# A change to a kernel

A Trainium2 kernel in raw Bass. Each change is traced through the code before it is run; then its result is given, and at the end why.

## The inputs

From the reference program:

~~~python
D_MODEL = 1024
BATCH = 1
SEQ = 256
DEPTH = 2
HEAD_DIM = 64
BRANCH_WIDTH = D_MODEL
N_BRANCH = 3
SSM_INNER = BRANCH_WIDTH
SSM_HEAD_DIM = 64
SSM_HEADS = SSM_INNER // SSM_HEAD_DIM
SSM_GROUPS = 4
SSM_HEADS_PER_GROUP = SSM_HEADS // SSM_GROUPS
SSM_STATE = 128
SSM_CONV_DIM = SSM_INNER + 2 * SSM_GROUPS * SSM_STATE
CONV_WIDTH = 4
SSD_CHUNK = 128
SWA_HEADS = BRANCH_WIDTH // HEAD_DIM
SWA_KV_HEADS = 4
SWA_GROUP = SWA_HEADS // SWA_KV_HEADS
SWA_WINDOW = 128
SWA_BLOCK = 128
FOX_HEADS = BRANCH_WIDTH // HEAD_DIM
FOX_BLOCK = 128
ROPE_THETA = 10000.0
NORM_EPS = 1e-6
IN_SIZES = (SSM_CONV_DIM, SSM_INNER, SSM_HEADS,
            SWA_HEADS * HEAD_DIM, SWA_KV_HEADS * HEAD_DIM, SWA_KV_HEADS * HEAD_DIM, BRANCH_WIDTH,
            FOX_HEADS * HEAD_DIM, FOX_HEADS * HEAD_DIM, FOX_HEADS * HEAD_DIM, FOX_HEADS, BRANCH_WIDTH,
            N_BRANCH * D_MODEL)
N_IN = sum(IN_SIZES)
DEPTH_2 = 1
MEM_LEN = 256
SSM_WIDTH = 512
SSM_GROUP = 16
SSM_STATE_2 = 64
def setup_inputs(seed=0):
    out = dict(first_inputs(seed))
    for name, value in second_inputs(seed + 1).items():
        if name != "x":
            out[name + "_2"] = value
    return out
def setup_inputs(seed=0):
    import zlib
    import numpy as np
    out = dict(_drawn_inputs(seed))
    spreads = {}
    factors = {'sinks': 3.731,
     'g_mem_2': 8.0,
     'lam_re_2': 64.0,
     'log_dt_2': 173.504,
     'c_im_2': 28.816,
     'g_q_2': 26.126,
     'g_k_2': 35.378,
     'g_qm_2': 6.594,
     'g_km_2': 7.961,
     'b_group_2': 52.976,
     'b_expert_2': 36.951,
     'lam_im_2': 8.0,
     'b_re_2': 8.0,
     'b_im_2': 8.0,
     'c_re_2': 8.0,
     'w_glu_2': 4.385,
     'g_ffn_2': 6.909}
    for name, (base, spread) in spreads.items():
        noise = np.random.default_rng([zlib.crc32(name.encode()), seed]).standard_normal(out[name].shape)
        drawn = base * np.exp(spread * noise) if base else spread * noise
        out[name] = __import__('jax').numpy.asarray(drawn.astype(out[name].dtype))
    for name, factor in factors.items():
        out[name] = (out[name] * factor).astype(out[name].dtype)
    return out
~~~

## The kernel

This version passes the check below. Parts that the changes do not touch are left out, as marked.

~~~python
from contextlib import ExitStack
from dataclasses import dataclass
import itertools
import numpy as np
import concourse.bass as bass
from concourse import mybir
F32 = mybir.dt.float32
F32R = mybir.dt.float32r
BF16 = mybir.dt.bfloat16
I32 = mybir.dt.int32
ALU = mybir.AluOpType
ACT = mybir.ActivationFunctionType
AX = mybir.AxisListType.X
ADD, SUB, MUL, MAX, MIN = ALU.add, ALU.subtract, ALU.mult, ALU.max, ALU.min
P = 128
D = 1024
S = 256
T = S // P
# ... lines 19 to 27 left out
CH = 512
# ... lines 29 to 40 left out
SG, SH, SN = 32, 16, 64
ST = SG * SN // P
# ... lines 43 to 50 stand in the diff
SLOT_QUARTERS = SLOTS // 256
LAST_START = [SLOTS - (P // 2 if paired else P) for paired in PAIRED]
UNITS_OF = 12
N_UNITS = UNITS_OF * BLOCKS
RING, LOOK = 8, 6
# ... lines 56 to 82 left out
def braid(main, **sides):
    for side, pieces in BRAID:
        next(sides[side])
        for _ in range(pieces):
# ... lines 87 to 100 left out
class Own:
# ... lines 102 to 104 left out
    def did(self, inst, sem=None, value=None):
        sem = self.sem if sem is None else sem
        if value is None:
            value = self.n.get(sem.name, 0) + 1
        self.n[sem.name] = value
        inst.then_inc(sem, 1)
        self.last = (sem, value)
# ... lines 112 to 152 left out
def build(nc, d, out):
    ctx = ExitStack()
    with ctx:
# ... lines 156 to 159 left out
        def over_tile(name, cols, tile, skip=0, dt=F32R):
            return nc.alloc_sbuf_tensor_at(name, [P, cols], dt, offset=starts[tile] + 4 * skip)
# ... lines 162 to 164 left out
        in_ident, in_consts, in_cols, in_rows, in_mem, in_pos = (sem("in_" + n) for n in ("ident", "consts", "cols", "rows", "mem", "pos"))
# ... lines 166 to 173 left out
        full = [sem(f"full{i}") for i in range(8)]
# ... lines 175 to 188 left out
        in_moe = [sem(f"in_moe{i}") for i in range(6)]
# ... lines 190 to 195 left out
        consts = sb("consts", 1280)
# ... lines 197 to 201 left out
        R = [sb(f"r{i}", T * D) for i in range(11)]
        w_raw = sb("w_raw", 6 * PK * CH)
        w_halves = [(sb(f"w_hi{i}", PK * CH, F32R), sb(f"w_lo{i}", PK * CH, F32R)) for i in range(4)]
        bias_rows = [sb(f"bias{i}", CH) for i in range(2)]
# ... lines 206 to 208 left out
        scratch = [sb(f"scratch{i}", CH) for i in range(4)]
# ... lines 210 to 213 left out
        selmask = sb("selected_mask", T * S, BF16)
        bank_all = ctx.enter_context(nc.psum_tensor("bank", [P, 8 * CH], F32))
        banks = [bank_all[:, i * CH:(i + 1) * CH] for i in range(8)]
        ident, upto, ones_gt = consts[:, 0:128], consts[:, 128:256], consts[:, 256:512]
        ones, above = consts[:, 256:384], consts[:, 384:512]
# ... lines 219 to 274 left out
        def split(tag, src, pair, n_k, ready=None, heads=None, col0=None, whole=False):
            scaled_splits[0] += col0 is not None and not whole
            return Split(tag, src, pair, n_k, ready, heads, col0, scaled_splits[0], whole)
        def cols_of(tag, w, c0, n, dst3, dcol, kind="plain", scale=None, lhs=hT, whole=False):
            got = []
            for o in range(0, n, CH):
                m = min(CH, n - o)
                got.append(Chunk((tag, o // CH), lhs, w[:, c0 + o:c0 + o + m], KD, m, kind,
                                 dst=lambda t, o=o, m=m: dst3[:, t, dcol + o:dcol + o + m], scale=scale, whole=whole))
            return got
        def mix_of(tag, y3, n_k, wg, wp, bias, first, lhs=None, **ready):
            whole = n_k < KD
            yk = lhs if lhs is not None else (y_all[:, 0:n_k, :],) if whole else tuple(a[:, 0:n_k, :] for a in yT)
            hk = (h_all,) if whole else hT
            sp = None if y3 is None else split(tag, y3, yk, n_k, whole=whole, **ready)
            got = []
            for i, n0 in enumerate(range(0, D, CH)):
                got.append(Chunk((tag, "gate", i), hk, wg[:, n0:n0 + CH], KD, CH, "gate", bias=None if bias is None else bias[:, n0:n0 + CH],
                                 split=sp if i == 0 else None, whole=whole))
                got.append(Chunk((tag, "branch", i), yk, wp[:, n0:n0 + CH], n_k, CH, "branch", first=first, needs=sp,
                                 dst=lambda t, n0=n0: m3[:, t, n0:n0 + CH], whole=whole))
            return got
        def out_of(tag, w, ready, whole=False, scale=None):
# ... lines 298 to 329 left out
        for l in range(LAYERS):
# ... lines 331 to 334 left out
            thin = Chunk(("narrow", l), hT, d["w_narrow"][l], KD, NARROW, "turned", dst=scratch[0][0:NARROW, 0:S], pk=KD)
# ... lines 336 to 348 left out
            L.append(e)
# ... lines 350 to 368 left out
        def gate_place(tag):
            if tag == "dsa":
                return lambda n, t: scratch[2 * n + t][:, :]
            tile = R[{"mem": 7, "ssm": 5}[tag]]
            return lambda n, t: tile[:, (2 * n + t) * CH:(2 * n + t + 1) * CH]
        def mix2(i, tag, y3, wup, lhs=None, first=False, **ready):
            yk, place = (y_all[:, 0:4, :],) if lhs is None else lhs, gate_place(tag)
            sp = None if y3 is None else split((tag, 2), y3, yk, 4, whole=True, **ready)
# ... lines 377 to 389 left out
        pieces = []
        def add_pieces(c):
            if c.pk == KD:
                pieces.append((c.src.rearrange("p (k n) -> p k n", k=KD), c.n, KD))
                return
            for k0 in range(0, c.n_k, PK):
                pieces.append((c.src[k0 * P:(k0 + PK) * P, :].rearrange("(k p) n -> p k n", p=P), c.n, PK))
# ... lines 397 to 402 left out
        n_halved = len(pieces)
# ... lines 404 to 406 left out
        def first_unit(x):
            return 0 if x == 0 else UNITS_OF * x - 4
        def units_in(x):
            return 8 if x == 0 else UNITS_OF if x < BLOCKS else 4
        def step_of(u):
            return (0, u) if u < 8 else (1 + (u - 8) // UNITS_OF, (u - 8) % UNITS_OF)
        def whole_unit(u):
            x, i = step_of(u)
            return PAIRED[x - 1] and x > 0 and i in ((8, 9) if x < BLOCKS else (0, 1))
        halved_units = [u for u in range(N_UNITS) if not whole_unit(u)]
        halved_before = list(itertools.accumulate((not whole_unit(u) for u in range(N_UNITS)), initial=0))
# ... lines 418 to 421 left out
            return hi[:, c:c + D], lo[:, c:c + D]
        def halves_due(u):
# ... lines 424 to 433 stand in the diff
        windows = [tuple(by_k(over_tile(f"window_{n}{i}", KD * P, *window_at[n, i])[:, :], KD) for n in ("hi", "lo")) for i in range(2)]
        def stationary(x):
# ... lines 436 to 448 left out
        slots = over_tile("slots", T * SLOTS, "scratch0")[:, :].rearrange("p (t s) -> p t s", t=T)
        router = by_k(R[1][:, 0:KD * (NGRP + EXP)], KD)
# ... lines 451 to 458 stand in the diff
        position = bias_rows[1][:, 240:244]
# ... lines 460 to 466 stand in the diff
        start_i = bias_rows[1][:, 384:384 + BLOCKS].bitcast(I32)
        row_i = bias_rows[1][:, 424:424 + BLOCKS].bitcast(I32)
        unit_row, lane, index_row = consts[:, 1088:1216], consts[:, 1267:1268], consts[:, 1218:1250]
        counting, stacked = consts[:, CH:2 * CH], consts[:, CH:CH + P // 2]
# ... lines 471 to 473 left out
        def halves(n):
            hi, lo = w_halves[n % 4]
            _, cols, k = pieces[n]
            return tuple(a[:, 0:k * cols].rearrange("p (k n) -> p k n", k=k) for a in (hi, lo))
        def raw_of(n):
            c = (n % 6) * PK * CH
            _, cols, k = pieces[n]
            return w_raw[:, c:c + k * cols].rearrange("p (k n) -> p k n", k=k)
        acc, used_at, last_pv = {}, {}, {}
# ... lines 483 to 492 left out
        def tensor_program(e):
# ... lines 494 to 507 left out
            def transposes(key, blocks, width=4, first=0):
                for g, b0 in enumerate(range(0, len(blocks), width), first):
# ... lines 510 to 512 left out
                    done.then_inc(full[b], 1)
            def blocks_of(y3, n_k):
                return [y3[:, t, k * P:(k + 1) * P] for t in range(T) for k in range(n_k)]
            def do_split(s):
                if s.ready is not None and not s.by_columns:
                    e.wait_ge(*s.ready)
                w = width_of(s)
                for g, _, k in groups_of(s):
                    t = g % T if s.by_columns else g * w // s.n_k
                    if s.heads is not None:
# ... lines 523 to 528 left out
            def await_split(s, group=None):
                if group is not None:
                    await_drained(("split", s.tag, group))
                elif s.col0 is None or s.whole:
# ... lines 533 to 550 left out
            def used(n, inst):
                inst.then_inc(w_used, 1)
                n_used[0] += 1
                used_at[n] = (w_used, n_used[0])
            def dense(chunks):
                for c in chunks:
                    if c.split is not None:
                        do_split(c.split)
                    by_columns = c.needs is not None and c.needs.by_columns
                    if c.needs is not None:
                        await_split(c.needs, 1 if by_columns else None)
                    if c.out == "turned":
# ... lines 563 to 566 left out
                        done.then_inc(full[b], 1)
                        used_at[n] = (full[b], acc[(c.name, 0)][1])
                        yield
                        continue
                    if c.whole:
                        mine = []
                        for i in range(T * c.n_k // PK):
# ... lines 574 to 576 left out
                            if t == 0:
                                mine.append(whole_piece())
# ... lines 579 to 584 left out
                            if k0 + PK == c.n_k:
                                done.then_inc(full[b], 1)
                                used_at[n] = (full[b], acc[(c.name, t)][1])
                            elif t == T - 1:
# ... lines 589 to 593 left out
                    if c.bias is not None:
                        slot = n_bias[0] % 2
                        n_bias[0] += 1
                        e.wait_ge(in_bias[slot], 16 * ((n_bias[0] + 1) // 2))
                        for t, (b, bank) in enumerate(got):
                            done = e.matmul(bank[:, 0:c.n], inverse[:, t * P:(t + 1) * P], bias_halves[slot][:, 0:c.n], start=True, stop=False)
                        done.then_inc(bias_used, 1)
                    for k0 in range(0, c.n_k, c.pk):
                        if c.halved is not None and k0 in (0, 4):
# ... lines 603 to 607 left out
                        for t, (b, bank) in enumerate(got):
                            for k in range(PK):
                                kk = k0 + k
                                done = product(bank[:, 0:c.n], tuple(a[:, kk, t * P:(t + 1) * P] for a in c.lhs), (hi[:, k, :], lo[:, k, :]),
                                               kk == 0 and c.bias is None, kk == c.n_k - 1)
                            if ends:
                                done.then_inc(full[b], 1)
# ... lines 615 to 619 left out
            def attention(tag, units, heads, dv, keys_of, products, rest, v_of, p_buf, pT_buf):
                per_bank = min(CH // dv, heads)
                filled = {}
                for i in range(len(units) + 2):
                    if i < len(units):
# ... lines 625 to 630 left out
                        for j in range(2):
                            last[j].then_inc(full[got[j][0]], 1)
                    if 1 <= i <= len(units):
# ... lines 634 to 641 left out
                        done.then_inc(full[b], 1)
                    if i >= 2:
# ... lines 644 to 647 left out
                        for j in range(2):
# ... lines 649 to 660 left out
                            if filled[g] == per_bank:
                                done.then_inc(full[b], 1)
                    yield
            def mamba(l):
                for half in range(2):
                    await_drained((((f"xbc{half}", l), 1), 1))
                    transposes(("raw", l, half), blocks_of(xbc[half], KD))
                    if half == 0:
# ... lines 669 to 672 left out
                        done.then_inc(full[b], 1)
# ... lines 674 to 683 left out
                e.matmul(bank[:, 16:32], upto, adt[:, 1, :], start=True, stop=True).then_inc(full[b], 1)
# ... lines 685 to 687 left out
                for g in range(0, GROUPS, 2):
# ... lines 689 to 691 left out
                    done.then_inc(full[b], 1)
                yield
                for t in range(T):
# ... lines 695 to 697 left out
                    done.then_inc(full[b], 1)
                yield
                todo = [(t, g) for t in range(T) for g in range(GROUPS)]
                for n in range(len(todo) + 1):
                    if n < len(todo):
# ... lines 703 to 707 left out
                        done.then_inc(full[b], 1)
                    if n >= 1:
# ... lines 710 to 719 left out
                        done.then_inc(full[b], 1)
# ... lines 721 to 743 left out
            def forget(l):
# ... lines 745 to 752 left out
                done.then_inc(full[b], 1)
# ... lines 754 to 800 left out
            def sparse():
# ... lines 802 to 806 left out
                for t in range(T):
                    for par in range(2):
# ... lines 809 to 812 left out
                        done.then_inc(full[b], 1)
# ... lines 814 to 818 left out
                def masks(h, t, dst):
                    return e.matmul(dst, idbf[:, :], selmask[:, t * S:(t + 1) * S], start=False, stop=True)
# ... lines 821 to 833 left out
            def ssm():
# ... lines 835 to 837 left out
                def inputs(u):
                    k, j2 = divmod(u, 2)
                    e.wait_ge(in_b[k % 2], 32 * (k // 2 + 1))
                    for w in range(2):
# ... lines 842 to 844 left out
                        done.then_inc(full[b], 1)
                def outputs(k):
# ... lines 847 to 853 left out
                    done.then_inc(full[b], 1)
# ... lines 855 to 867 left out
                for k in range(0, 4, 2):
# ... lines 869 to 872 left out
                    done.then_inc(full[b], 1)
# ... lines 874 to 878 left out
            def route_quarter(q):
# ... lines 880 to 886 left out
                if q == 3:
                    done.then_inc(full[b], 1)
# ... lines 889 to 899 left out
            def moe():
                gate_up, down, turned, chosen_banks, misc = Banks([0, 1]), Banks([2, 3]), Banks([4]), Banks([5, 6]), Banks([7])
                route_quarter(2)
                turn_quarter(3)
                route_quarter(3)
# ... lines 905 to 917 stand in the diff
                def select(q, f, ring=chosen_banks):
                    i, half = divmod(f, 2)
# ... lines 920 to 924 left out
                    done.then_inc(full[b], 1)
                def turn_hidden(x):
# ... lines 927 to 939 left out
                    done.then_inc(full[b], 1)
# ... lines 941 to 947 left out
                for x in range(BLOCKS + 1):
                    for i in range(units_in(x)):
                        u = first_unit(x) + i
# ... lines 951 to 960 left out
                        if i == units_in(x) - 4 and x:
                            await_drained(("hid", x - 1))
# ... lines 963 to 969 stand in the diff
                        else:
# ... lines 971 to 981 left out
                            else:
                                k = i % 4
                                for n, (b, bank) in enumerate(got):
# ... lines 985 to 990 left out
                                    done = product(bank[:, :], tuple(a[:, k * P:(k + 1) * P] for a in hid_t[(x - 1) % 2]),
# ... lines 992 to 998 stand in the diff
            for l in range(LAYERS):
# ... lines 1000 to 1019 left out
        def vector_program(v):
# ... lines 1021 to 1023 left out
            def await_full(key):
                b, n = acc[key]
                v.wait_ge(full[b], n)
# ... lines 1027 to 1032 left out
            def ts(out_, a, s1, s2, op0, op1=None, sem=None, value=None):
                o.did(v.tensor_scalar(out_, a, s1, s2, op0) if op1 is None else v.tensor_scalar(out_, a, s1, s2, op0, op1), sem, value)
            def stt(out_, a, s1, b, op0, op1, sem=None, value=None):
                o.did(v.scalar_tensor_tensor(out_, a, s1, b, op0, op1), sem, value)
            def rsqrt(r, x, scale, tmp, by=None):
                var, guess = (var_made, rs_guess) if by is None else by
                ts(x, x, scale, EPS, MUL, ADD, var)
                v.wait_ge(guess, nx(guess))
                for _ in range(1 if by is None else 2):
# ... lines 1042 to 1060 left out
            def split_half(s, half):
                for j in range(T):
# ... lines 1063 to 1066 left out
                    tt(by_k(scratch[2 + j][:, :], 4), by_k(bank[:, :], 4), bc(small_cols[:, s.col0 + 4 * half:s.col0 + 4 * half + 4], P), MUL, drained[b], n)
                for j in range(T):
                    hi, lo = (a[:, 4 * half:4 * half + 4, j * P:(j + 1) * P] for a in s.pair)
                    v.wait_ge(half_made, nx(half_made))
                    tt(lo, by_k(scratch[2 + j][:, :], 4), hi.bitcast(F32), SUB, split_made)
# ... lines 1072 to 1083 left out
            def do_split(s):
                groups = list(groups_of(s))
                w = width_of(s)
                if s.whole:
                    for g, (dst,), k in groups if s.col0 is not None else ():
# ... lines 1089 to 1091 left out
                if s.col0 is None:
# ... lines 1093 to 1097 left out
                for g in range(len(groups) + 1):
                    if g < len(groups):
# ... lines 1100 to 1103 left out
                        tt(by_k(scratch[2 + g % 2][:, 0:w * P], w), by_k(bank[:, 0:w * P], w), bc(small_cols[:, s.col0 + k:s.col0 + k + w], P), MUL, drained[b], n)
                    if g:
                        hi, lo = groups[g - 1][1]
                        v.wait_ge(half_made, nx(half_made))
                        tt(lo, by_k(scratch[2 + (g - 1) % 2][:, 0:w * P], w), hi.bitcast(F32), SUB, split_made)
            def evict(c, tiles):
                for t in tiles if c.out != "turned" else ():
                    if c.out == "silu":
                        e_t = scratch[n_silu[0] % 2]
# ... lines 1113 to 1116 left out
                    elif c.out == "branch" and c.whole:
# ... lines 1118 to 1126 left out
                    elif c.out == "branch":
                        await_drained(((c.name[0], "gate", c.name[2]), t))
                        b, n, bank = await_full((c.name, t))
                        if c.first:
                            stt(c.dst(t), scratch[2 + t][:, :], 1.0, bank[:, :], ADD, MUL, drained[b], n)
                        else:
                            stt(scratch[2 + t][:, :], scratch[2 + t][:, :], 1.0, bank[:, :], ADD, MUL, drained[b], n)
                            o.prev()
                            tt(c.dst(t), c.dst(t), scratch[2 + t][:, :], ADD, merged_ready)
                    elif c.out == "residual":
# ... lines 1137 to 1142 left out
            def feed(upto):
                while n_fed[0] <= min(upto, n_halved - 1):
# ... lines 1145 to 1180 left out
            def mamba(l):
# ... lines 1182 to 1184 left out
                offset = small_cols[:, col["conv_b"]:col["conv_b"] + 16]
# ... lines 1186 to 1466 left out
            def sparse():
# ... lines 1468 to 1504 left out
                for t in range(T):
# ... lines 1506 to 1536 left out
                    ts(selmask[:, t * S:(t + 1) * S], isc, -1.0, -NEG, ADD, MUL, sel_ready)
# ... lines 1538 to 1634 left out
            def first_of_highest(x, m, top, hot, key):
                order = consts[:, 1056:1056 + m].unsqueeze(1).to_broadcast([P, T, m])
# ... lines 1637 to 1646 left out
            def low_half(n):
                v.wait_ge(m_hi, n + 1)
                hi, lo = unit_halves(n)
                tt(lo, unit_raw(halved_units[n]), hi.bitcast(F32), SUB, m_lo)
# ... lines 1651 to 1655 left out
            def bridge():
                yield
# ... lines 1658 to 1663 stand in the diff
                gain_quarter(1)
                yield
                gain_quarter(2)
                yield
            def route():
# ... lines 1669 to 1696 left out
                over_groups(second, h2)
                tt(hot1, hot1, hot2, ADD)
                o.prev()
                over_groups(chosen, h1)
# ... lines 1701 to 1707 stand in the diff
                stt(key, total, 64.0, key, MUL, ADD)
                stt(key_col, total_col, 64.0, lane[0:EXP, :], MUL, ADD)
# ... lines 1710 to 1718 left out
                for i, col in enumerate((lane[0:EXP, :], count_col)):
                    ts(order_cols[:, EXP + i * BLOCKS:EXP + (i + 1) * BLOCKS], block_rank[0:EXP, :], rank_col, col, ALU.is_equal, MUL, order_in)
# ... lines 1721 to 1727 stand in the diff
                o.prev()
                tt(tok(place), tok(bank[:, 0:T * EXP]), offset.unsqueeze(1).to_broadcast([P, T, EXP]), ADD, drained[b], n)
                tt(count_all, by_rank[:, EXP + BLOCKS:EXP + 2 * BLOCKS], block_skip, SUB)
                tt(offset_all, by_rank[:, EXP + 2 * BLOCKS:EXP + 3 * BLOCKS], block_skip, ADD, drained[bo], no)
                o.prev()
                tt(placed, both, place.unsqueeze(1).to_broadcast([P, 2, T * EXP]), MUL)
# ... lines 1734 to 1746 left out
            def starts():
                tt(start_f, offset_all, block_last, MIN)
                o.prev()
                o.did(v.tensor_copy(start_i, start_f), starts_ready)
                tt(before, offset_all, start_f, SUB)
                o.prev()
                tt(beyond, before, count_all, ADD)
# ... lines 1754 to 1761 left out
            def low_quarter(q):
                half, t = QUARTERS[q]
                dst, src = quarter_of(q)
                v.wait_ge(ht_hi_made, q + 1)
                stt(dst[1], src, row_r[:, t:t + 1], dst[0].bitcast(F32), MUL, SUB, ht_lo_made)
# ... lines 1767 to 1785 left out
            def move_window(x):
# ... lines 1787 to 1790 left out
                start = v.value_load(start_i[0:1, x:x + 1], min_val=0, max_val=LAST_START[x])
                if x >= 2:
                    v.wait_ge(m_used, first_unit(x - 2) + 8)
                v.tensor_copy(window_parts(x)[1], xs[1][:, :, bass.DynSlice(start, SLOTS - LAST_START[x])]).then_inc(window_lo, 1)
            def moe():
# ... lines 1796 to 1822 stand in the diff
                            v.wait_ge(drained[bg], ng)
                            bu, nu = acc[("up", y)]
                            v.wait_ge(m_used, first_unit(y) + 8)
# ... lines 1826 to 1829 left out
                        if x and i == (3 if x < BLOCKS else 0):
# ... lines 1831 to 1833 left out
                            if PAIRED[x - 1]:
                                whole, part = hid_whole[(x - 1) % 2], hid_part[(x - 1) % 2]
                                o.did(v.tensor_tensor(whole, gate_t[(x - 1) % 2], bank[:, FF // 2:FF], MUL), drained[b], n)
# ... lines 1837 to 1842 stand in the diff
                            tt(part[1], whole[:, P:2 * P], part[0].bitcast(F32), SUB, hid_halves)
# ... lines 1844 to 1850 stand in the diff
                            move_window(x + 1)
                        if (x, i) == (1, 5):
# ... lines 1853 to 1863 left out
            def first(l):
# ... lines 1865 to 1871 left out
                if l == 0:
                    v.wait_ge(in_ident, 16)
                    v.wait_ge(in_consts, 16)
                    o.did(v.tensor_copy(maskbf[:, 0:3 * P], consts[:, 512:896]))
                    o.did(v.tensor_copy(picks[:, :], consts[:, 1250:1267]))
# ... lines 1877 to 1910 left out
        def scalar_program(a):
# ... lines 1912 to 1915 left out
            def await_full(key):
                b, n = acc[key]
                a.wait_ge(full[b], n)
# ... lines 1919 to 1922 left out
            def feed(upto):
                while n_fed[0] <= min(upto, n_halved - 1):
# ... lines 1925 to 1927 left out
                    if n >= 4:
                        a.wait_ge(*used_at[n - 4])
# ... lines 1930 to 1945 left out
            def split_half(s, half):
                for j in range(T):
                    await_drained(("split", s.tag, 2 * half + j))
                    a.copy(s.pair[0][:, 4 * half:4 * half + 4, j * P:(j + 1) * P], by_k(scratch[2 + j][:, :], 4)).then_inc(half_made, 1)
            def do_split(s):
                w = width_of(s)
                if s.whole:
                    for g, (dst,), k in groups_of(s) if s.col0 is None else ():
                        b, bank = await_full(("split", s.tag, g))
                        if s.scale is None:
# ... lines 1956 to 1959 left out
                for g, (hi, lo), k in groups_of(s):
                    if s.col0 is None:
                        b, bank = await_full(("split", s.tag, g))
                        a.copy(hi, by_k(bank[:, 0:w * P], w)).then_inc(half_made, 1)
                    else:
                        await_drained(("split", s.tag, g))
                        a.copy(hi, by_k(scratch[2 + g % 2][:, 0:w * P], w)).then_inc(half_made, 1)
            def evict(c, tiles):
# ... lines 1968 to 1973 left out
                for t in tiles:
                    if c.out == "plain":
# ... lines 1976 to 1978 left out
                        else:
                            by = row_r if c.scale is None else row_q
                            a.mul(c.dst(t), bank[:, 0:c.n], by[:, t:t + 1]).then_inc(drained[b], 1)
                    elif c.out == "silu":
# ... lines 1983 to 1985 left out
                        a.activation(scratch[len(silus) % 2][:, 0:c.n], bank[:, 0:c.n], ACT.Tanh, scale=row_h[:, t:t + 1]).then_inc(tanh_made, 1)
                        silus.append((c.name, t))
                    elif c.out == "gate" and c.whole:
                        b, bank = await_full((c.name, t))
                        a.activation(c.dst(t), bank[:, :], ACT.Tanh, scale=0.5).then_inc(drained[b], 1)
                    elif c.out == "gate":
                        if gate_free[t] is not None:
                            a.wait_ge(*gate_free[t])
                        if t == 0 and c.split is not None and c.split.col0 is not None and not c.split.whole:
                            a.wait_ge(split_made, 4 * c.split.order)
                        b, bank = await_full((c.name, t))
                        a.activation(scratch[2 + t][:, :], bank[:, :], ACT.Tanh, scale=row_h[:, t:t + 1]).then_inc(drained[b], 1)
# ... lines 1998 to 2183 left out
            def move_window(x):
# ... lines 2185 to 2188 left out
                start = a.value_load(start_i[0:1, x:x + 1], min_val=0, max_val=LAST_START[x])
                if x >= 2:
                    a.wait_ge(m_used, first_unit(x - 2) + 8)
# ... lines 2192 to 2198 stand in the diff
                    await_full(("router",))
                a.copy(unit_halves(n)[0], unit_raw(u)).then_inc(m_hi, 1)
# ... lines 2201 to 2223 left out
            def moe():
                square_quarter(3).then_inc(squares_summed, 1)
                a.wait_ge(token_factor, 1)
# ... lines 2227 to 2234 stand in the diff
                    for i in range(units_in(x)):
                        u = first_unit(x) + i
# ... lines 2237 to 2250 left out
                        for n in halves_due(u):
                            high_half(n)
                        if x and PAIRED[x - 1] and i == (4 if x < BLOCKS else 0):
                            await_drained(("hid", x - 1))
                            a.copy(hid_part[(x - 1) % 2][0], hid_whole[(x - 1) % 2][:, P:2 * P]).then_inc(hid_product, 1)
# ... lines 2256 to 2262 stand in the diff
                            move_window(x + 1)
                        if x < BLOCKS and i == 5:
                            b, n = acc[("gate", x)]
                            a.wait_ge(m_used, first_unit(x) + 4)
# ... lines 2267 to 2325 left out
        def pool_program(g):
# ... lines 2327 to 2340 left out
            def gate_biases(upto):
                every = [c for l in range(LAYERS) for c in L[l]["forget"] + L[l]["last"] if c.bias is not None]
                for c in every[n_bias[0]:upto]:
# ... lines 2344 to 2348 left out
            def scale_quarter(k):
                c0, c1 = quarter_mats(k)[2:4]
                tmc = [r[:, :].rearrange("p (i c) -> p i c", i=4) for r in bias_rows]
# ... lines 2352 to 2364 left out
            def braided():
                g.wait_ge(bias_used, sum(c.bias is not None for e in L for c in e["forget"] + e["last"]))
# ... lines 2367 to 2393 left out
            for l in range(LAYERS):
                per = len([c for c in L[l]["forget"] + L[l]["last"] if c.bias is not None])
# ... lines 2396 to 2405 left out
        def sync_program(s):
            n_piece, n_fed = [0], [0]
            def feed(upto):
                while n_fed[0] <= min(upto, len(pieces) - 1):
                    n = n_fed[0]
                    n_fed[0] += 1
                    if n >= 6 + n_halved:
                        s.wait_ge(*used_at[n - 6])
                    elif n >= 6:
                        s.wait_ge(w_lo, n - 5)
                    s.dma_start(raw_of(n), pieces[n][0]).then_inc(in_raw[n % 6], 16)
# ... lines 2417 to 2445 left out
            def ssm():
                yield
                for u in range(8):
                    if u in (1, 3):
                        for w in range(2):
                            b, n = acc[("bu", u // 2, 1, w)]
                            s.wait_ge(full[b], n)
                        load_b(u // 2 + 2)
                    if u in (3, 5):
                        b, n = acc[("ys", (u - 3) // 2)]
                        s.wait_ge(full[b], n)
# ... lines 2457 to 2467 left out
            s.dma_start(ident, d["consts"][:, 0:P]).then_inc(in_ident, 16)
# ... lines 2469 to 2472 left out
            s.dma_start(consts[:, P:1280], d["consts"][:, P:1280]).then_inc(in_consts, 16)
# ... lines 2474 to 2487 left out
            s.wait_ge(full[b], n)
# ... lines 2489 to 2491 left out
                load_b(k)
                load_c(k)
# ... lines 2494 to 2511 stand in the diff
                wr = R[1][:, 0:KD * n_r].rearrange("p (k n) -> p k n", k=KD)
# ... lines 2513 to 2516 left out
                s.dma_start(counting, d["consts"][:, 1280:1280 + CH]).then_inc(in_counting, 16)
                s.dma_start(bias_rows[0][:, 0:3 * BLOCKS], d["consts"][:, 1280 + CH:1280 + CH + 3 * BLOCKS]).then_inc(in_blocks, 16)
                b, n = acc[("split", ("mem", 2), 1)]
                s.wait_ge(full[b], n)
# ... lines 2521 to 2533 stand in the diff
            s.wait_ge(stored, 16 * T)
def shape_constants():
# ... lines 2536 to 2559 left out
    c[:, 1280 + CH:] = BLOCK_RANK + BLOCK_SKIP + LAST_START
    return c
def kernel(**inputs):
# ... lines 2563 to 2568 left out
    def add(v):
        c0 = sum(x.shape[1] for x in cols)
        cols.append(v.reshape(-1, P).T)
        return c0
    for l in range(LAYERS):
# ... lines 2574 to 2576 left out
        at.append(e)
    e = {n: add(a[n + "_2"][0]) for n in ("g_mem", "g_mix", "g_ffn", "lam_re", "lam_im", "d_skip")}
    e["log_dt"] = add(np.repeat(a["log_dt_2"][0], SN))
    at.append(e)
    rows, rat = [], []
    def addr(v):
        r0 = sum(len(x) for x in rows)
        rows.append(v.reshape(-1))
        return r0
    for l in range(LAYERS):
        rat.append(addr(a["dt_bias"][l]))
# ... lines 2588 to 2592 left out
    rat.append(e)
# ... lines 2594 to 2603 left out
    arrays = {"x": a["x"][0], "w_in": a["w_in"], "w_proj": a["w_proj"], "w_out": a["w_out"],
              "consts": shape_constants(), "cols": np.concatenate(cols, 1), "rows": np.concatenate(rows)[None, :],
# ... lines 2606 to 2612 left out
    for n in ("w_mem_kv", "w_glu", "w_up_ssm", "w_up_dsa", "w_up_mem", "w_group", "w_expert", "w_gate", "w_up", "w_down"):
        arrays[n] = a[n + "_2"][0]
    feed, d = {}, {}
    for n, v in arrays.items():
        v = np.ascontiguousarray(v)
        feed["in_" + n] = v
        d[n] = nc.dram_tensor("in_" + n, v.shape, mybir.dt.from_np(v.dtype), kind="ExternalInput").ap()
    d["cols_at"], d["rows_at"] = at, rat
    d["gate_rows"] = nc.dram_tensor("gate_rows", (3, LAYERS * 3 * D), F32R, kind="Internal").ap()
    d["y_rows"] = nc.dram_tensor("y_rows", (2 * S, D), F32, kind="Internal").ap()
    out = nc.dram_tensor("out_x", (S, D), F32, kind="ExternalOutput").ap()
# ... lines 2624 to 2626 left out
~~~

## The check

Each version is built for the chip and then run in the instruction-level simulator with its race detector on. The run must end, and the outputs must be finite and agree with the reference within bounds. A version can fail by a data race, a semaphore race, a deadlock, NaN or inf, wrong values, a read of memory that it has not written, or a refusal by the build. The simulator fills memory that was never written with NaN and refuses most reads of bytes that still belong to an earlier tile.

## Change 1, to the kernel above

~~~diff
--- before.py
+++ after.py
@@ -43,8 +43,8 @@
 TOPK = min(256, S // 4)
 EXP, FF = 32, 512
 NGRP, EPG = 4, 8
-BLOCK_RANK = [0, 0, 1, 1, 2, 2] + list(range(3, EXP))
-BLOCK_SKIP = [0, P, 0, P, 0, P] + [0] * (EXP - 3)
+BLOCK_RANK = [0, 0, 1, 1, 2, 3, 4, 5, 6, 2] + list(range(7, EXP))
+BLOCK_SKIP = [0, P, 0, P, 0, 0, 0, 0, 0, P] + [0] * (EXP - 7)
 BLOCKS = len(BLOCK_RANK)
 PAIRED = [min(S, 2 * S // (r + 1)) - skip <= P // 2 for r, skip in zip(BLOCK_RANK, BLOCK_SKIP)]
 SLOTS = 2 * S
@@ -424,10 +424,13 @@
             return range(*(min(halved_before[u + i] + LOOK, len(halved_units)) for i in range(2)))
         def slot_of(i):
             return R[8 + i][:, :] if i < 3 else w_raw[:, (i - 3) * 2 * D:(i - 2) * 2 * D]
+        def load_of(u):
+            x, i = step_of(u)
+            return (i // 2, x) if x < BLOCKS and i < 8 else (4 + i % 4 // 2, x - 1)
         def unit_raw(u):
-            return slot_of((u // 2) % 6)[:, (u % 2) * D:(u % 2 + 1) * D]
+            return slot_of(load_of(u)[0])[:, (u % 2) * D:(u % 2 + 1) * D]
         def fill_steps(x):
-            return (3, 4, 5, 6, 7) if x == 0 else (1, 3, 5) if x == 1 else ()
+            return (6, 7) if x == 0 else (0, 1, 2, 3, 4, 5) if x == 1 else ()
         ht = [tok(over_tile(f"ht_{n}", T * D, f"r{2 + i}")[:, :]) for i, n in enumerate(("hi", "lo"))]
         xs = tuple(by_k(over_tile(f"xs_{n}", KD * SLOTS, f"r{4 + 2 * j}")[:, :], KD) for j, n in enumerate(("hi", "lo")))
         window_at = {("hi", 0): ("r2", 0), ("lo", 0): ("r2", D), ("hi", 1): ("scratch2", 0), ("lo", 1): ("r0", D)}
@@ -451,8 +454,10 @@
         gain_row = R[1][:, D:2 * D]
         block_rank, block_skip, block_last = (bias_rows[0][:, i * BLOCKS:(i + 1) * BLOCKS] for i in range(3))
         count, offset = bias_rows[0][:, 108:140], bias_rows[0][:, 140:172]
-        chosen, second = (bias_rows[0][:, 240 + 64 * i:304 + 64 * i] for i in range(2))
-        both = bias_rows[0][:, 240:368].rearrange("p (c e) -> p c e", c=2)
+        chosen_bf = nc.alloc_sbuf_tensor_at("chosen", [P, 2 * T * EXP], BF16, offset=starts["bias0"] + 4 * 240)
+        chosen, second = (chosen_bf[:, i * T * EXP:(i + 1) * T * EXP] for i in range(2))
+        upto_bf, ones_bf = selmask[:, 0:P], selmask[:, P:2 * P]
+        both = chosen_bf[:, :].rearrange("p (c e) -> p c e", c=2)
         place = bias_rows[0][:, 368:432]
         key = bias_rows[0][:, 432:464]
         placed = bias_rows[1][:, 112:240].rearrange("p (c e) -> p c e", c=2)
@@ -460,7 +465,7 @@
         start_f, before, beyond = (bias_rows[1][:, 248 + 36 * i:248 + 36 * i + BLOCKS] for i in range(3))
         key_col, rank_col, count_col, offset_col = (bias_rows[1][0:EXP, 460 + i:461 + i] for i in range(4))
         expert_i = bias_rows[1][:, 464:464 + BLOCKS].bitcast(I32)
-        offset_all, count_all = (scratch[2][:, 224 + 36 * i:224 + 36 * i + BLOCKS] for i in range(2))
+        offset_all, count_all = (bias_rows[0][:, c:c + BLOCKS] for c in (304, 172))
         order_cols = scratch[2][0:EXP, 0:EXP + 3 * BLOCKS]
         ahead, ahead_count = scratch[2][0:EXP, 160:192], scratch[2][0:EXP, 192:224]
         position_i = bias_rows[1][:, 376:380].bitcast(I32)
@@ -905,13 +910,13 @@
                 e.wait_ge(mask_ready, 1)
                 b, bank = take(misc, ("count",))
                 m0, m1 = chosen[:, 0:EXP], chosen[:, EXP:2 * EXP]
-                e.matmul(bank[:, 0:EXP], upto, m0, start=True, stop=True)
-                e.matmul(bank[:, EXP:2 * EXP], ones, m0, start=True, stop=False)
-                e.matmul(bank[:, EXP:2 * EXP], upto, m1, start=False, stop=True)
-                e.matmul(bank[:, 2 * EXP:3 * EXP], ones, m0, start=True, stop=False)
-                e.matmul(bank[:, 2 * EXP:3 * EXP], ones, m1, start=False, stop=True)
-                e.matmul(bank[0:EXP, 3 * EXP:3 * EXP + 1], m0, ones[:, 0:1], start=True, stop=False)
-                e.matmul(bank[0:EXP, 3 * EXP:3 * EXP + 1], m1, ones[:, 0:1], start=False, stop=True).then_inc(full[b], 1)
+                e.matmul(bank[:, 0:EXP], upto_bf, m0, start=True, stop=True)
+                e.matmul(bank[:, EXP:2 * EXP], ones_bf, m0, start=True, stop=False)
+                e.matmul(bank[:, EXP:2 * EXP], upto_bf, m1, start=False, stop=True)
+                e.matmul(bank[:, 2 * EXP:3 * EXP], ones_bf, m0, start=True, stop=False)
+                e.matmul(bank[:, 2 * EXP:3 * EXP], ones_bf, m1, start=False, stop=True)
+                e.matmul(bank[0:EXP, 3 * EXP:3 * EXP + 1], m0, ones_bf[:, 0:1], start=True, stop=False)
+                e.matmul(bank[0:EXP, 3 * EXP:3 * EXP + 1], m1, ones_bf[:, 0:1], start=False, stop=True).then_inc(full[b], 1)
                 e.wait_ge(order_in, 4)
                 b, bank = take(turned, ("order",))
                 e.matmul(bank[:, 0:EXP + 3 * BLOCKS], ones[0:EXP, :], order_cols, start=True, stop=True).then_inc(full[b], 1)
@@ -963,7 +968,7 @@
                             got = [take(down, ("down", x - 1, n)) for n in range(2)]
                         if whole_unit(u):
                             k, raw = i % 4, unit_raw(u)
-                            e.wait_ge(in_moe[(u // 2) % 6], 16 * (u // 12 + 1))
+                            e.wait_ge(in_moe[load_of(u)[0]], 16 * (load_of(u)[1] + 1))
                             for n, (b, bank) in enumerate(got):
                                 done = e.matmul(bank[0:P // 2, :], hid_whole[(x - 1) % 2][:, k * P // 2:(k + 1) * P // 2],
                                                 raw[:, n * CH:(n + 1) * CH], start=k == 0, stop=k == 3)
@@ -992,7 +997,7 @@
                                                    (hi[:, n * CH:(n + 1) * CH], lo[:, n * CH:(n + 1) * CH]), k == 0, k == 3)
                         done.then_inc(m_used, 1)
                         if i in fill_steps(x):
-                            f = 5 * x + fill_steps(x).index(i)
+                            f = 2 * x + fill_steps(x).index(i)
                             if f == 0:
                                 e.wait_ge(slots_ready, 2)
                             select(1, f)
@@ -1658,6 +1663,7 @@
                 v.wait_ge(in_router, 32)
                 g_ffn = small_cols[:, COLS2["g_ffn"]:COLS2["g_ffn"] + KD]
                 tt(router, router, bc(g_ffn, NGRP + EXP), MUL, router_ready)
+                o.did(v.tensor_copy(selmask[:, 0:2 * P], consts[:, P:3 * P]))
                 yield
                 v.wait_ge(in_gain, 16)
                 gain_quarter(0)
@@ -1701,7 +1707,6 @@
                 o.prev()
                 o.did(v.tensor_copy(key, index_row), mask_ready)
                 low_quarter(0)
-                low_quarter(1)
                 v.wait_ge(in_blocks, 16)
                 b, n, bank = await_full(("count",))
                 total, total_col = bank[:, T * EXP:(T + 1) * EXP], bank[0:EXP, 3 * EXP:3 * EXP + 1]
@@ -1721,7 +1726,7 @@
                 o.prev()
                 ts(order_cols[:, 0:EXP], ident[0:EXP, 0:EXP], offset_col, None, MUL, sem=order_in)
                 ts(order_cols[:, EXP + 2 * BLOCKS:EXP + 3 * BLOCKS], block_rank[0:EXP, :], rank_col, offset_col, ALU.is_equal, MUL, order_in)
-                low_quarter(2)
+                low_quarter(1)
                 bo, no, by_rank = await_full(("order",))
                 o.did(v.tensor_copy(expert_i, by_rank[:, EXP:EXP + BLOCKS]), order_ready)
                 o.did(v.tensor_copy(offset, by_rank[:, 0:EXP]))
@@ -1796,27 +1801,25 @@
                 route()
                 v.wait_ge(in_counting, 16)
                 slots_of(0)
+                low_quarter(2)
                 low_quarter(3)
                 fill(0, 1)
                 fill(0, 3)
                 low_half(0)
                 fill(0, 5)
+                low_half(1)
                 fill(0, 7)
-                low_half(1)
+                for n in range(2, LOOK):
+                    low_half(n)
                 slots_of(1)
                 tt(stacked, ident[:, 0:P // 2], ident[:, P // 2:P], ADD, stacked_made)
-                low_half(2)
                 starts()
-                for n in range(3, LOOK):
-                    low_half(n)
                 weighing = weights()
                 next(weighing)
                 late, halves_of = [], []
                 for x in range(BLOCKS + 1):
                     for i in range(units_in(x)):
                         u = first_unit(x) + i
-                        for n in halves_due(u):
-                            low_half(n)
                         y = x if i == 8 else 0 if (x, i) == (1, 0) else None
                         if y is not None and y < BLOCKS:
                             bg, ng = acc[("gate", y)]
@@ -1837,6 +1840,8 @@
                                 halves_of.append((x, whole, part))
                             else:
                                 tt(lo[:, :], bank[:, :], hi[:, :].bitcast(F32), SUB, drained[b], n)
+                        for n in halves_due(u):
+                            low_half(n)
                         if halves_of and (i == 5 or x == BLOCKS):
                             at, whole, part = halves_of.pop()
                             v.wait_ge(hid_product, sum(PAIRED[:at]))
@@ -1844,7 +1849,7 @@
                         if late and late[0][0] <= u:
                             fill(*late.pop(0)[1])
                         if i in fill_steps(x):
-                            f = 5 * x + fill_steps(x).index(i)
+                            f = 2 * x + fill_steps(x).index(i)
                             if f % 2:
                                 late.append((u + 1, (1, f)))
                         if i == (8 if x else 4) and x + 1 < BLOCKS:
@@ -2192,7 +2197,7 @@
                 a.copy(window_parts(x)[0], xs[0][:, :, bass.DynSlice(start, SLOTS - LAST_START[x])]).then_inc(window_hi, 1)
             def high_half(n):
                 u = halved_units[n]
-                a.wait_ge(in_moe[(u // 2) % 6], 16 * (u // 12 + 1))
+                a.wait_ge(in_moe[load_of(u)[0]], 16 * (load_of(u)[1] + 1))
                 if n >= RING:
                     a.wait_ge(m_used, halved_units[n - RING] + 1)
                 elif n == 0:
@@ -2227,8 +2232,10 @@
                 for q in range(len(QUARTERS)):
                     high_quarter(q)
                 for f in range(0, 8, 2):
+                    if f == 6:
+                        high_half(0)
                     fill(0, f)
-                for n in range(LOOK):
+                for n in range(1, LOOK):
                     high_half(n)
                 late = []
                 for x in range(BLOCKS + 1):
@@ -2256,7 +2263,7 @@
                         if late and late[0][0] <= u:
                             fill(*late.pop(0)[1])
                         if i in fill_steps(x):
-                            f = 5 * x + fill_steps(x).index(i)
+                            f = 2 * x + fill_steps(x).index(i)
                             if f % 2 == 0:
                                 late.append((u + 1, (1, f)))
                         if i == (8 if x else 4) and x + 1 < BLOCKS:
@@ -2494,18 +2501,16 @@
             run(dense(e2["u"]))
             braid(dense(e2["side"]), S=ssm(), C=idle(14), M=idle(8))
             run(dense(e2["memory"]))
-            n_load = [0]
-            def load_half(expert, kind, j):
-                n = n_load[0]
-                n_load[0] += 1
-                if n >= 6:
-                    u = 2 * (n - 6)
+            def load_half(expert, x, kind, j):
+                slot = 2 * ("w_gate", "w_up", "w_down").index(kind) + j
+                if x:
+                    u = first_unit(x - 1) + 2 * slot if slot < 4 else first_unit(x) + 8 + 2 * j
                     s.wait_ge(*((m_used, u + 2) if whole_unit(u) else (m_lo, halved_before[u + 2])))
-                elif n >= 3:
+                elif slot >= 3:
                     for r in range(2):
-                        s.wait_ge(*used_at[max(m for m in range(len(pieces)) if m % 6 == 2 * (n - 3) + r)])
+                        s.wait_ge(*used_at[max(m for m in range(len(pieces)) if m % 6 == 2 * (slot - 3) + r)])
                 source = d[kind][bass.DynSlice(expert, 1)].rearrange("e (p k) n -> p (e k n)", p=P)
-                s.dma_start(slot_of(n % 6), source[:, j * 2 * D:(j + 1) * 2 * D]).then_inc(in_moe[n % 6], 16)
+                s.dma_start(slot_of(slot), source[:, j * 2 * D:(j + 1) * 2 * D]).then_inc(in_moe[slot], 16)
             def bridge():
                 s.wait_ge(states_ready, 4)
                 n_r = NGRP + EXP
@@ -2521,13 +2526,21 @@
                 yield from idle(len(BRIDGE))
             weave(dense(e2["last"]), bridge(), n_pieces(e2["last"]), BRIDGE)
             s.wait_ge(order_ready, 1)
-            before_it = None
-            for x in range(BLOCKS + 1):
-                expert = s.value_load(expert_i[0:1, x:x + 1], min_val=0, max_val=EXP - 1) if x < BLOCKS else None
-                for y, kind in ((expert, "w_gate"), (expert, "w_up"), (before_it, "w_down")):
-                    for j in range(2 if y is not None else 0):
-                        load_half(y, kind, j)
-                before_it = expert
+            experts = []
+            def load_down(x, j, whole):
+                if 0 <= x < BLOCKS and whole == whole_unit(first_unit(x + 1) + (8 if x + 1 < BLOCKS else 0) + 2 * j):
+                    load_half(experts[x], x, "w_down", j)
+            for x in range(BLOCKS + 2):
+                if x < BLOCKS:
+                    experts.append(s.value_load(expert_i[0:1, x:x + 1], min_val=0, max_val=EXP - 1))
+                    load_half(experts[x], x, "w_gate", 0)
+                    load_half(experts[x], x, "w_gate", 1)
+                for j in range(2):
+                    load_down(x - 2, j, True)
+                    if x < BLOCKS:
+                        load_half(experts[x], x, "w_up", j)
+                for j in range(2):
+                    load_down(x - 1, j, False)
             for t in range(T):
                 s.wait_ge(x_final, t + 1)
                 s.dma_start(out[t * P:(t + 1) * P, :], x3[:, t, :]).then_inc(stored, 16)
~~~

### Trace

1. Hunks in order.
   - `BLOCK_RANK`/`BLOCK_SKIP`: block order; feeds `PAIRED`, `LAST_START`, `halved_units`.
   - `load_of`, `unit_raw`, `fill_steps`: raw slots 0..5 (`R[8..10]`, `w_raw`); select steps.
   - `chosen_bf`: BF16 over bias0; `upto_bf`/`ones_bf` in `selmask`.
   - `offset_all`, `count_all`: scratch2 to bias0.
   - Count matmuls: BF16 operands, the same bank regions.
   - Whole-unit `in_moe` wait; `f = 2 * x + ...` in three programs.
   - Vector: copy into `selmask`; `low_quarter`, `low_half`, `halves_due` moved.
   - Scalar: `in_moe` wait; `high_half(0)` ahead of `fill(0, 6)`.
   - Sync: `load_half`, `load_down`, `experts` list.

2. Block table. Lengths are 10+25=35 for both lists, the old 6+29=35. The capacities `min(256, 512//(r+1)) - skip` are 256,128,256,128,170,128,102,85,73,42, then 64 at rank 7 and less after. So `PAIRED` is False for x=0..8 and True from 9. The old table had the 42-slot block at x=5, with several transitions; now there is one. Ranks and skips enter through `block_rank`, `block_skip` and `LAST_START`, all derived, and rank 2's second half still has skip 128. Closed.

3. Does each unit find its own slot? In `load_of`, x=0 and 0<x<35 with i<8 give slot i//2, round x; i=8..11 give 4,4,5,5 with round x-1; x=35, i=0..3 give 4,4,5,5, round 34. `load_half` uses gate 0,1, up 2,3, down 4,5, once per block each. `first_unit(x)=12x-4` is even, so `u % 2` equals `i % 2`. The wait `16 * (round + 1)` matches one DMA of 16 per slot per block. Closed.

4. Is a slot reloaded before its readers finish? For x≥1 and slot<4, `u = first_unit(x-1) + 2*slot` is block x-1's pair in that slot. For down, `u = first_unit(x) + 8 + 2*j` is down x-1, used in step x. The wait is `m_lo >= halved_before[u+2]`, which comes after the high copy since `low_half` waits `m_hi, n + 1`, or `m_used, u + 2` for whole units. At x=10, down of 9 j=0 reuses slot 4 from down 8: u=first_unit(9)+8=112, `PAIRED[8]` is False, so the `m_lo` branch applies. For x=0, slots 3..5 wait for residues 0..5 of `pieces`. The next increment on one `in_moe` therefore cannot precede consumption of the earlier round. No race here.

5. Is each down load issued once, in order? `whole_unit(first_unit(x+1)+8+2j)` is True only for j=0 and paired x. Down 8 j=0 goes at the end of trip 9; down 9 j=1 ends trip 10; down 9 j=0 goes in trip 11 after the gates. Down 34 j=1 goes in trip 35 and j=0 in trip 36, the last of `range(BLOCKS + 2)`. Once each, rising.

6. Can the single sync queue deadlock? The late load is down x-1 j=0, issued in trip x+1 for step x, i=8. Ahead of it are gate loads x+1, waiting on `m_lo` for step x, i=0..3. Those low halves need ring entries eight halves back, used in step x-1, and loads from trip x. They do not need the unit at i=8. `up` x+1 waits on step x, i=4..7, also before i=8. In a paired step, i=4 calls for halved index 10, the first gate of x+1: its load waits only for step x, i=0,1. In a nonpaired step, i=2 calls for unit i=8, whose load ends trip x behind waits on step x-1. At i=10 of a paired step the call is for index 14, `up` of x+1, behind the down load that waits `m_used` from step x-1, i=9. At the end, step 35 i=0 needs trip 36, waiting `m_used` for step 34, i=9. No cycle.

7. Startup. Scalar does fills 0,2,4, `high_half(0)`, fill 6, `high_half(1..5)`; vector does fills 1,3, `low_half(0)`, 5, `low_half(1)`, 7. Select 7 reuses bank 5 after fill 0. `low_half(1)` waits for fill 6 and `high_half(1)`, neither of which needs fill 7. Units 0..5 need slots 0..2, loaded at once after `order_ready`. `slots_of(1)` still precedes the unit loop. `low_quarter(2)` and (3) now follow `slots_of(0)` but precede the vector's first fill, and `high_quarter` precedes scalar's fills. The select waits are left out.

8. Later selects. f is 0,1 at u=6,7, then 2..7 at u=8..13: eight in all. Even f drain on scalar at the next u, odd on vector. Select 2 at u=8 needs scalar's u=7; select 3 at u=9 needs vector's u=8, whose eviction waits (`m_used` ≥ 8, gate 0 drained) are met by then. Select 6 at u=12 needs scalar's u=11 fill, and select 7 at u=13 needs vector's u=12, past its hidden eviction at (1,3). This asks that PE has transposed the hidden tile by u=11. The call of `turn_hidden` is left out; PE must see it drained by i=8, or i=0 in the last step, and vector's pattern is 3 or 0. No printed line puts it after i=3.

   Are slots 256..511 filled in time? Blocks 0 and 1 lie in slots 0..255 since rank 0 has at most 256. `move_window(2)` comes at (1,8), after fills f=6 at (1,5) and f=7 at (1,6). Closed.

9. Moved `halves_due` on vector. With `LOOK` 6, halves for u..u+5 exist before iteration u, so its earlier evictions do not starve PE. Scalar issues its high halves before the paired `await_drained(("hid", x - 1))`, so vector's wait on `m_hi` does not close a loop. At x=35, i=0 vector stores `whole` before waiting on `hid_product`. Closed.

10. bias0 overlays. 128 BF16 take 256 bytes, columns 240..303. `offset_all` is 304..338, below `place` at 368; `count_all` is 172..206, after `offset` 140..171. The block constants end at 105. No printed view collides. `both` is two BF16 runs of 64, read by vector into F32 `placed`. The hidden lines of `over_groups` write only masks; 0 and 1 are exact in BF16.

11. `selmask`. `consts[:, P:3*P]` is columns 128..383: `upto`, then `ones`. The copy is in vector's bridge, and PE's count waits `mask_ready`, set by a later vector instruction after `o.prev()`. The copy's own semaphore counts upward, so later own waits cover it. Did PE still read the attention mask there? Sparse attention precedes the bridge on PE, and vector has since waited on banks filled by later PE matmuls; the Trainium skill says matmuls complete in program order. Closed. The count matmuls pair BF16 with BF16 and accumulate in FP32 PSUM, so the counts are exact.

12. `experts` keeps 35 loaded values. The older loop also performed 35 loads; whether list references hold registers is builder behaviour that is not printed, so no finding rests on it.

13. Weighing: no printed fault. The riskiest new access is the late paired down load into slot 4, closed by `s.wait_ge(*((m_used, u + 2) if whole_unit(u) else ...))` and by its place before the `up` loads. Residual risk is the hidden `turn_hidden` position, the hidden ring overlays and the register pool. The forecast is that the version passes.

Verdict before the run: it passes the check (chance of passing: 77 in 100).

### Result

The version passed the check. It also gave the right result on a Trainium2 chip.

## Why change 1 passed

A near version failed with a data race:

~~~text
RaceCondition: Single-core race (core 0)
WRITE(window_hi1_70) without proper synchronization with prior op READ(scratch2) which is DVE instruction #1514, but this WRITE is only synchronized with DVE instructions through #1512.
Prior Instruction I-12726 : DVE TensorTensor wait:S[dve]>=802 out=[dt.float32@bias1_set+320:[[512, 128], [1, 35]]] in=[dt.float32@bias1_set+284:[[512, 128], [1, 35]], dt.float32@scratch2_set+260:[[512, 128], [1, 35]]] op=AluOpType.add  update:S[dve]++1
[cut]
~~~

From that version to this one:

~~~diff
--- before.py
+++ after.py
@@ -466,5 +466,5 @@
         key_col, rank_col, count_col, offset_col = (bias_rows[1][0:EXP, 460 + i:461 + i] for i in range(4))
         expert_i = bias_rows[1][:, 464:464 + BLOCKS].bitcast(I32)
-        offset_all, count_all = (scratch[2][:, 224 + 36 * i:224 + 36 * i + BLOCKS] for i in range(2))
+        offset_all, count_all = (bias_rows[0][:, c:c + BLOCKS] for c in (304, 172))
         order_cols = scratch[2][0:EXP, 0:EXP + 3 * BLOCKS]
         ahead, ahead_count = scratch[2][0:EXP, 160:192], scratch[2][0:EXP, 192:224]
~~~

The easiest place to break is the tail of `starts()`. After `v.tensor_copy(start_i, start_f), starts_ready`, vector still runs `tt(before, offset_all, start_f, SUB)` and `tt(beyond, before, count_all, ADD)`. `window_at["hi", 1]` overlays scratch2, and scalar copies into it in `move_window(1)` at (x, i) = (0, 4).

The near version kept `count_all` at scratch2+260. Its message names that read: bias1+284 (`before`) plus scratch2+260 into bias1+320 (`beyond`), DVE #1514, with the window write ordered only through #1512. #1512 is likely the `start_i` copy; the waits of `move_window` are left out.

The first kernel had the same overlay. There scalar's `fill(1, 0)` at u=4 preceded the window copy. It needed select 0, issued after unit 3, whose low half came in program order after `starts()` on vector. Change 1 starts the selects at `(6, 7)` and puts every low half below `LOOK` before `starts()`. At u=4 the high half n=10 waits for the load of slot 1, gated by `m_lo` 4, and for `m_used` 3; no printed wait there needs the end of `starts()`.

The line `for c in (304, 172)` moves both tables to bias0, so no `tt` that follows `starts_ready` in `starts()` reads scratch2. As the message shows, a signal covers only the instructions up to it. The simulator passed this version and it was right on a chip; no chip result of the near version is shown.

The trace in hindsight. The forecast was right, but the real risk was not closed. Step 10 only checked that the new columns fit in bias0: 304..338 and 172..206, which recount correctly. No step asked what reads scratch2 after `starts_ready`, or which order the new `fill_steps` and low halves removed.

Step 4's "At x=10, down of 9 j=0" holds only for the step that uses the load: it is issued in trip 11, as step 5 says, with `load_half`'s x equal to 9; u=112 is right.

Step 13 named the late slot 4 load as the "riskiest new access", while the near run points at the scratch2 window, which step 13 does not name.

Steps 7 and 8 rested on left-out lines for select waits and `turn_hidden`, and step 12 left the held expert values open. The pass settles these for this run.

To carry over. When a change moves work to before a signalling instruction or delays another engine's wait, list what the signaller still reads after its increment, and check it against every buffer the waiter then overwrites, overlays included.
